# A change to a kernel

A Trainium2 kernel in raw Bass. Each change is traced through the code before it is run; then its result is given, and at the end why.

## The inputs

From the reference program:

~~~python
D_MODEL = 1024
BATCH = 1
SEQ = 256
DEPTH = 2
N_A_LAYERS = DEPTH // 2
N_B_LAYERS = DEPTH - N_A_LAYERS
SSM_EXPAND = 2
D_INNER = SSM_EXPAND * D_MODEL
SSM_HEAD_DIM = 64
SSM_HEADS = D_INNER // SSM_HEAD_DIM
SSM_GROUPS = 4
SSM_STATE = 128
CONV_WIDTH = 4
CHUNK = 256
CONV_DIM = D_INNER + 2 * SSM_GROUPS * SSM_STATE
SSM_IN_DIM = D_INNER + CONV_DIM + SSM_HEADS
MLA_HEADS = 16
QK_NOPE = 64
QK_ROPE = 32
V_HEAD = 64
Q_LORA = 384
KV_LORA = 256
ROPE_BASE = 10000.0
Q_BLOCK = 128
MLA_IN_DIM = Q_LORA + MLA_HEADS * V_HEAD
EPS = 1e-6
MIX_WIDTH = D_MODEL
ATT_WIDTH = MIX_WIDTH // 2
FOURIER_WIDTH = MIX_WIDTH - ATT_WIDTH
N_HEADS = 8
HEAD_DIM = ATT_WIDTH // (2 * N_HEADS)
V_HEAD_DIM = 2 * HEAD_DIM
N_FGROUPS = 4
FGROUP_DIM = FOURIER_WIDTH // N_FGROUPS
IN_COLS = 3 * ATT_WIDTH + FOURIER_WIDTH
D_FF = ((8 * D_MODEL + 3 * 256 - 1) // (3 * 256)) * 256
LN_EPS = 1e-5
SUBLN_EPS = 1e-5
ALPHA = (2.0 * DEPTH) ** 0.25
BETA = (8.0 * DEPTH) ** -0.25
LAMBDA_STD = 0.1
def setup_inputs(seed=0):
    out = dict(first_inputs(seed))
    for name, value in second_inputs(seed + 1).items():
        if name != "x":
            out[name + "_2"] = value
    return out
def setup_inputs(seed=0):
    import zlib
    import numpy as np
    out = dict(_drawn_inputs(seed))
    spreads = {}
    factors = {'g_pre': 4.7,
     'ssm_conv_b': 4.995,
     'ssm_g_out': 7.182,
     'kv_g_in': 8.0,
     'kv_g_latent': 8.0,
     'mla_g_q': 8.0,
     'g_final': 5.251,
     'ln_in_g_2': 5.166,
     'ln_in_b_2': 3.84,
     'lam_params_2': 2.725,
     'subln_g_2': 40.258,
     'b_f_2': 35.855,
     'ln1_g_2': 3.946,
     'ln1_b_2': 3.719,
     'ln2_g_2': 3.865,
     'ln2_b_2': 10.217}
    for name, (base, spread) in spreads.items():
        noise = np.random.default_rng([zlib.crc32(name.encode()), seed]).standard_normal(out[name].shape)
        drawn = base * np.exp(spread * noise) if base else spread * noise
        out[name] = __import__('jax').numpy.asarray(drawn.astype(out[name].dtype))
    for name, factor in factors.items():
        out[name] = (out[name] * factor).astype(out[name].dtype)
    return out
~~~

## The kernel

This version passes the check below. Parts that the changes do not touch are left out, as marked.

~~~python
import math
from contextlib import ExitStack
import numpy as np
import concourse.bass as bass
from concourse import mybir
F32 = mybir.dt.float32
F32R = mybir.dt.float32r
I32 = mybir.dt.int32
ACT = mybir.ActivationFunctionType
ALU = mybir.AluOpType
AX = mybir.AxisListType.X
P = 128
S = 256
T = S // P
D = 1024
KT = D // P
DEPTH = 2
D_INNER, SSM_HEADS, SSM_GROUPS, SSM_STATE, SSM_HD = 2048, 32, 4, 128, 64
CONV_DIM, CONV_W = D_INNER + 2 * SSM_GROUPS * SSM_STATE, 4
HPG = SSM_HEADS // SSM_GROUPS
GW = D_INNER // SSM_GROUPS
MH, NOPE, ROPE, VH = 16, 64, 32, 64
QKD = NOPE + ROPE
# ... lines 24 to 30 left out
D_FF = 2816
LN_EPS = 1e-5
ALPHA = (2.0 * DEPTH) ** 0.25
# ... lines 34 to 38 left out
FF_UNITS = D_FF // S
# ... lines 40 to 97 left out
def fill_plan():
# ... lines 99 to 111 left out
    for l in range(DEPTH):
# ... lines 113 to 118 left out
        plan += [(("ff", l, j), "v") for j in range(FF_UNITS)]
# ... lines 120 to 132 left out
for _name, _w in (("conv_w", 24 * CONV_W), ("conv_b", 24), ("g_pre0", KT), ("g_pre1", KT),
                  ("g_out", 16), ("kv_g", KT), ("g_lat", 2), ("g_q", 3), ("b_f", DEPTH * 4),
                  ("subln", DEPTH * 2)):
# ... lines 136 to 138 left out
for _name, _w in (("a_log", 32), ("dt_bias", 32), ("d_skip", 32), ("lam", DEPTH * 4 * HD)):
    ROW[_name] = (ROW_W, ROW_W + _w)
    ROW_W += _w
def build(nc, x, wstream, tables, vecs, rows, pos, wsmall, wf, params, out):
    with ExitStack() as ctx:
        def sb(name, shape, dt=F32):
            return ctx.enter_context(nc.sbuf_tensor(name, shape, dt))
        def sem(name):
            return ctx.enter_context(nc.semaphore(name))
# ... lines 148 to 154 left out
        res = sb("res", [P, T, D])
# ... lines 156 to 159 left out
        par = sb("par", [P, 2, 2, D])
        ones = sb("ones", [P, P])
        neghalf = sb("neghalf", [P, 16])
# ... lines 163 to 177 left out
        def acc_bank(n, t, b):
            return X[t] if n in (2, 4) and b == 1 else G[2 * b + t]
# ... lines 180 to 188 left out
        def scal(n):
            at[0] += n
            assert at[0] <= 960
            return small[:, at[0] - n:at[0]]
        ssq = scal(2 * 16)
        rstd = scal(2 * 16)
        acoef = scal(32)
        dt = scal(64)
        dta = scal(64)
        sp = [scal(64) for _ in range(5)]
        clx = small[:, at[0] - 320:at[0] - 192].rearrange("p (t r h) -> p t r h", t=T, r=2)
        ncl, ex, earg = sp[2], sp[3], sp[4][:, 0:32]
        lamv = scal(16)
        krope = scal(2 * ROPE)
        nmax = scal(4)
        psm, prc = sp[0][:, 0:2 * MH], sp[0][:, 2 * MH:4 * MH]
        dsum = scal(2 * 2 * NH)
        drc = scal(4 * NH)
# ... lines 207 to 214 stand in the diff
        cbm = arena[:, 8192:9728].rearrange("p (g c) -> p g c", g=SSM_GROUPS)
        bct = arena[:, 9728:11776].rearrange("p (k c) -> p k c", k=8)
        mring = arena[:, 9728:9728 + MR * S].rearrange("p (r c) -> p r c", r=MR)
        xer = arena[:, 11264:12288].rearrange("p (r c) -> p r c", r=2)
        dxr = par[:, 1].rearrange("p r (t c) -> p r t c", t=T)
# ... lines 220 to 224 left out
        junk = arena[:, 8192:10240].rearrange("p (t c) -> p t c", t=T)
# ... lines 226 to 252 left out
        xsum = arena[:, 2048:4096].rearrange("p (t c) -> p t c", t=T)
# ... lines 254 to 267 left out
        sq_done = sem("sq_done")
        rs_done = sem("rs_done")
# ... lines 270 to 284 left out
        acc_psum, acc_read, lead_t0 = sem("acc_psum"), sem("acc_read"), sem("lead_t0")
# ... lines 286 to 295 left out
        ds_psum, ds_max, dp_done, da_done = sem("ds_psum"), sem("ds_max"), sem("dp_done"), sem("da_done")
        do_psum, do_ss, do_rs, do_done = sem("do_psum"), sem("do_ss"), sem("do_rs"), sem("do_done")
        f_full, f_copied, fy_hi, fy_lo = sem("f_full"), sem("f_copied"), sem("fy_hi"), sem("fy_lo")
        f_fold, cw_done = sem("f_fold"), sem("cw_done")
# ... lines 300 to 306 stand in the diff
        N_X, N_Y, N_H, N_CKV, N_CQ, N_F = 0, 1, 5, 6, 7, 8
        class Splitter:
            def __init__(self, eng, one):
                self.eng, self.one, self.n = eng, one, 0
            def until(self, name, ahead=AHEAD):
                while self.n < min(UNIT[name] + 1 + ahead, NU):
                    self.one(self.n)
                    self.n += 1
# ... lines 315 to 323 left out
        def _(sp):
# ... lines 325 to 327 left out
            for t in range(T):
                sp.dma_start(res[:, t, :], x[t * P:(t + 1) * P, :]).then_inc(x_in[t], 16)
# ... lines 330 to 344 left out
            last = 2 * DEPTH
            for t in range(T):
                for b in range(2):
                    sp.wait_ge(ln_done, 2 * T * last + 2 * t + b + 1)
                    c = slice(b * 512, (b + 1) * 512)
                    sp.dma_start(out[t * P:(t + 1) * P, c], res[:, t, c]).then_inc(out_sent, 16)
            sp.wait_ge(out_sent, 16 * 2 * T)
        @block.tensor
        def _(pe):
# ... lines 354 to 365 left out
            def tile_products(name, t, ah, al, kts, nks, width, banks, first, last):
# ... lines 367 to 371 left out
                for i, k in enumerate(kts):
                    h_ = ah[:, k, t * P:(t + 1) * P]
                    l_ = al[:, k, t * P:(t + 1) * P]
                    st = first and i == 0
                    if t == 0:
                        rest_ready(name, (i + 1) * width)
                    for b in range(nb):
                        c = slice(b * cw, (b + 1) * cw)
                        pe.matmul(banks[b][:, 0:cw], h_, wh[:, i, c], start=st, stop=False,
# ... lines 381 to 658 left out
            def acc_units(stage, names, ah_of, first_wait, skew, between):
# ... lines 660 to 691 left out
            def turn_tile_when(name, t):
                n = 2 * name[1] + (0 if name[0] == "h" else 1)
                turn_tile(name, t, lambda b: pe.wait_ge(ln_done, 2 * T * n + 2 * t + b + 1))
            def h1_turn(t):
                turn_tile(("h1",), t, lambda b: pe.wait_ge(acc_read, 2 * t + b + 1))
# ... lines 697 to 872 left out
            def lead_units(names, fills, banks, acc):
                for t in range(T):
                    pe.wait_ge(acc_read, 4 * acc + 2 * (t + 1))
# ... lines 876 to 884 left out
            for l in range(DEPTH):
                def v_products(i, t):
                    wait_emptied(pe, FILL["h", l, t, i])
                    return tile_products(("vu", l, i), t, ahi, alo, range(4 * i, 4 * i + 4), 4, 512, [G[2 + t]],
                                         i == 0, i == 1)
                pe.wait_ge(acc_read, 4 * (1 + 2 * l) + 2)
# ... lines 891 to 1007 left out
                def w_o_half(i, t, b):
                    pe.wait_ge(fy_lo, NG * l + (2 if i == 2 and b == 0 else 4))
                    mm = half_products(("w_o", l, i), t, b, bhi, blo, (2 * i, 2 * i + 1),
                                       acc_bank(2 + 2 * l, t, b), i == 2, False)
# ... lines 1012 to 1032 left out
                acc_tail(2 + 2 * l, [None] * 2 + [(("w_o", l, i), (2 * i, 2 * i + 1), o_ready(i)) for i in range(2)], 2,
                         lambda n: (bhi, blo), {(1, 1, 3): lambda: turn_tile_when(("hm", l), 0)})
                pe.wait_ge(ds_max, 2 * NH * (l + 1))
                lead_units([("gu", l, j, i) for j in range(2) for i in range(2)], ("hm", l),
                           [[X[0], X[1]], [G[0], G[1]]], 2 + 2 * l)
                def gate_up(j):
                    for i in range(2):
                        if i == 0:
                            pe.wait_ge(gu_done, T * (FF_UNITS * l + max(j, 3) - (j == 2) * 2))
                        streamed(("gu", l, j, i), ahi, alo, range(4 * i, 4 * i + 4), 4, 512,
                                 [[X[0]], [X[1]]], i == 0, i == 1)
                def ff_turn(j):
                    pe.wait_ge(gu_done, T * (FF_UNITS * l + j + 1))
# ... lines 1046 to 1050 left out
                for j in range(2, FF_UNITS):
                    gate_up(j)
                    ff_turn(j - 1)
                    if j < FF_UNITS - 1:
                        if j == 2:
                            pe.wait_ge(acc_read, 4 * (3 + 2 * l))
                        name, kts = down(j - 2)
                        wait_emptied(pe, FILL["ff", l, j - 2])
                        streamed(name, bhi, blo, kts, 2, D, [[G[0], G[2]], [G[1], G[3]]], j == 2, False)
                def last_ready(d):
                    def ready():
                        wait_emptied(pe, FILL["ff", l, d])
                    return ready
# ... lines 1064 to 1070 stand in the diff
            step = [0]
            def link(ins):
                step[0] += 1
                ins.then_inc(act_step, 1)
                act.wait_ge(act_step, step[0])
            def split_one(u):
# ... lines 1077 to 1082 left out
                if UNITS[u] in GAINED:
                    for gain, g, c0, w in GAINED[UNITS[u]]:
                        c = slice(c0, c0 + w)
                        ins = act.activation(whi[:, u % SPL, c], raw[:, u % RAW, c], ACT.Identity,
                                             scale=vcol(gain, g))
# ... lines 1088 to 1092 left out
            def load_par(k):
# ... lines 1094 to 1097 left out
                if k > 2:
                    act.wait_ge(ln_done, 2 * T * (k - 2))
                act.dma_start(par[:, k % 2, 0:n, :], params[r, :].partition_broadcast(P)
# ... lines 1101 to 1104 left out
            def squares(n, src, width, wait=None, between=None, scale=None):
                if n:
                    act.wait_ge(sq_done, T * squared[0])
                squared[0] += 1
                for t in range(T):
                    if wait:
                        wait(t)
                    act.activation(junk[:, t, 0:width], src(t), ACT.Square,
                                   scale=scale(t) if scale else 1.0,
# ... lines 1114 to 1119 stand in the diff
                bank = bank_of(f)
                if gain is None:
                    ins = act.copy(dst[:, k0:k0 + n, :], bank[:, 0:n * S].rearrange("p (k c) -> p k c", k=n))
                else:
                    for d_, k_, g_, i_ in [(dst, k0, *gain)] + (also or []):
                        for k in range(n):
                            ins = act.activation(d_[:, k_ + k, :], bank[:, k * S:(k + 1) * S],
                                                 ACT.Identity, scale=vcol(g_, i_ + k))
                ins.then_inc(tp_hi, 1)
            def tile_hi(name, t):
                for b in range(2):
                    f = FILL[(*name, t, b)]
                    act.wait_ge(tp_full, f + 1)
                    act.copy(ahi[:, 4 * b:4 * b + 4, t * P:(t + 1) * P],
                             TP[f % 2].rearrange("p (k c) -> p k c", k=4)).then_inc(tp_hi, 1)
            squares(N_X, lambda t: res[:, t, :], D, lambda t: act.wait_ge(x_in[t], 16))
# ... lines 1136 to 1140 left out
            for k in range(KT):
                f = FILL["x", k // 2]
                act.wait_ge(tp_full, f + 1)
                act.activation(ahi[:, k, :], bank_of(f)[:, k % 2 * S:(k % 2 + 1) * S], ACT.Identity,
                               scale=vcol("g_pre0", k)).then_inc(x_hi, 1)
# ... lines 1146 to 1149 left out
            def dt_exps():
# ... lines 1151 to 1153 left out
                act.activation(sp[1], sp[0], ACT.Exp, scale=-1.0).then_inc(dt_exp, 1)
            def angles():
                act.wait_ge(trig_pre, 1)
                act.activation(trig[:, 5, :, :], trig[:, 2, :, :], ACT.Sin)
                act.activation(trig[:, 3, :, :], trig[:, 2, :, :], ACT.Sin, scale=0.5).then_inc(trig_sin, 1)
                act.wait_ge(lam_pre, 1)
                act.activation(lamv[:, 4:8], lamv[:, 0:4], ACT.Exp).then_inc(lam_exp, 1)
            def last_taps(i):
                made(act, ("bc", i) if i < 4 else ("xs", i - 4))
                for n in (2 * i, 2 * i + 1):
# ... lines 1164 to 1166 left out
                    act.activation(conv[:, n % 4, :], conv_src(n), ACT.Identity,
                                   bias=vcol("conv_b", ct), scale=vcol("conv_w", CONV_W * ct + 3)
                                   ).then_inc(tap_done, 1)
            def conv_silu(n):
                act.wait_ge(conv_done, n + 1)
                if n < 8:
                    dst = bct[:, n, :]
                else:
# ... lines 1175 to 1177 left out
                    dst = xsf[:, i % 2, n % 2, :]
                act.activation(dst, conv[:, n % 4, :], ACT.Silu).then_inc(conv_act, 1)
# ... lines 1180 to 1208 left out
            def decays(p):
                act.wait_ge(bounded, p + 1)
                bank = X[p % 2]
                for j in range(2):
                    h = 2 * p + j
                    for t in range(T):
                        e_ = bank[:, j * S + t * P:j * S + (t + 1) * P]
                        ins = act.activation(e_, e_, ACT.Exp, bias=ncl[:, t * 32 + h:t * 32 + h + 1])
# ... lines 1217 to 1267 left out
            def row_scale(t):
                return rstd[:, 2 * N_H + t:2 * N_H + t + 1]
            tile_hi(("h1",), 0)
            split.until(("cq", 1), 0)
            squares(N_H, lambda t: res[:, t, :], D, lambda t: act.wait_ge(acc_read, 2 * (t + 1)),
                    lambda t: tile_hi(("h1",), 1) if t == 1 else None)
            split.until(("gate", 0), 0)
            act.wait_ge(rs_done, T * (N_H + 1))
# ... lines 1276 to 1285 left out
            act.wait_ge(sq_done, T * squared[0])
            for t in range(T):
                act.activation(gb[:, t, 0:512], X[t], ACT.Silu, scale=row_scale(t)).then_inc(gate_done, 1)
# ... lines 1289 to 1316 left out
            def mla_exp(h):
                act.wait_ge(s_max, h + 1)
                r, m = smr[:, h % 2, :], nmax[:, 2 * (h % 2):2 * (h % 2) + 2]
                act.activation(r[:, 0:S], r[:, 0:S], ACT.Exp, bias=m[:, 1:2], scale=-1.0,
                               accum_out=psm[:, MH + h:MH + h + 1])
                act.activation(r[:, S:S + P], r[:, S:S + P], ACT.Exp, bias=m[:, 0:1], scale=-1.0,
                               accum_out=psm[:, h:h + 1]).then_inc(p_done, 1)
# ... lines 1324 to 1329 left out
            for h in range(MH):
# ... lines 1331 to 1347 left out
                if h == 7:
                    act.wait_ge(half_done, T)
                    for t in range(T):
                        part_ready(("gate", 3), t, 6)
                        act.activation(gb[:, t, 512:1024], G[2 + t], ACT.Tanh, scale=half_scale[:, t:t + 1]
                                       ).then_inc(gate_tanh, 1)
                if h in A_SPLITS:
                    split.until(A_SPLITS[h], 0)
            halves_hi(("o", 3), ahi, 6)
            def load_wf(l):
# ... lines 1358 to 1376 stand in the diff
                    act.copy(cw[:, q, :], X[q]).then_inc(cw_done, 1)
                act.activation(wfs, X[1], ACT.Identity, scale=-1.0).then_inc(cw_done, 1)
                if l == 0:
# ... lines 1380 to 1383 left out
                def qk_out(i):
                    made(act, ("qk", l, i))
                    bank = G[QK_ORDER.index(i) % 2]
                    if i < 2:
                        for j in range(2):
                            ins = act.activation(qkt[:, 2 * i + j, :], bank[:, j * S:(j + 1) * S], ACT.Identity,
                                                 scale=const("q_scale")[:, 2 * i + j:2 * i + j + 1])
# ... lines 1391 to 1397 left out
                def probs(n):
# ... lines 1399 to 1401 left out
                    for t in range(T):
                        s_ = (h * 2 + c) * T + t
                        ins = act.activation(dpr[:, h % 2, c, t, :], dsr[:, n % 2, t, :], ACT.Exp,
                                             bias=m[:, t:t + 1], scale=-1.0,
                                             accum_out=dsum[:, s_:s_ + 1])
                    ins.then_inc(dp_done, 1)
                def fourier_out(kind, g):
# ... lines 1409 to 1414 left out
                    else:
                        act.activation(bhi[:, 4 + g, :], FB[g][:, 0:S], ACT.Identity,
                                       bias=vcol("b_f", 4 * l + g)).then_inc(fy_hi, 1)
# ... lines 1418 to 1425 left out
                for h in range(NH + 1):
# ... lines 1427 to 1434 left out
                    if h == 5:
                        made(act, ("vu", l, 3))
# ... lines 1437 to 1447 left out
                    for kind, g in fourier_steps(h):
                        fourier_out(kind, g)
                split.until(("gu", l, 0, 0), 0)
# ... lines 1451 to 1457 stand in the diff
                    load_par(4)
                    load_wf(1)
                def stage_split(name):
                    split.until(name, min(AHEAD, UNIT["down", l, FF_UNITS - 1] - UNIT[name]))
                for j in range(FF_UNITS):
                    stage_split(("gu", l, j, 1))
                    made(act, ("gu", l, j, 1))
                    if j >= 2:
                        act.wait_ge(gu_done, T * (FF_UNITS * l + j - 1))
# ... lines 1467 to 1469 left out
                    stage_split(("gu", l, j + 1, 1) if j + 1 < FF_UNITS else ("down", l, j - 1))
                    if j >= 4:
                        made(act, ("down", l, j - 4))
# ... lines 1473 to 1478 stand in the diff
            def link(ins):
                step[0] += 1
                ins.then_inc(dve_step, 1)
                dve.wait_ge(dve_step, step[0])
            def split_one(u):
                dve.wait_ge(w_hi, u + 1)
                if UNITS[u] in GAINED:
                    for gain, g, c0, w in GAINED[UNITS[u]]:
                        c = slice(c0, c0 + w)
                        ins = dve.scalar_tensor_tensor(wlo[:, u % SPL, c], raw[:, u % RAW, c],
                                                       vcol(gain, g), whi[:, u % SPL, c].bitcast(F32),
                                                       ALU.mult, ALU.subtract)
# ... lines 1491 to 1495 left out
                dve.tensor_tensor(wlo[:, u % SPL, c], raw[:, u % RAW, c],
                                  whi[:, u % SPL, c].bitcast(F32), ALU.subtract).then_inc(w_lo_v, 1)
                if u == 1 or u >= UNIT[WHOLE_FROM]:
# ... lines 1499 to 1501 left out
                    dve.tensor_tensor(wlo[:, u % SPL, c], raw[:, u % RAW, c],
                                      whi[:, u % SPL, c].bitcast(F32), ALU.subtract).then_inc(w_lo_p, 1)
            split = Splitter(dve, split_one)
            def halves_lo(name, hi, lo, k0, gain=None, n=2, also=None):
# ... lines 1506 to 1508 left out
                if gain is None:
                    ins = dve.tensor_tensor(lo[:, k0:k0 + n, :],
                                            bank[:, 0:n * S].rearrange("p (k c) -> p k c", k=n),
                                            hi[:, k0:k0 + n, :].bitcast(F32), ALU.subtract)
                else:
                    for h_, l_, k_, g_, i_ in [(hi, lo, k0, *gain)] + (also or []):
                        for k in range(n):
                            ins = dve.scalar_tensor_tensor(
                                l_[:, k_ + k, :], bank[:, k * S:(k + 1) * S], vcol(g_, i_ + k),
                                h_[:, k_ + k, :].bitcast(F32), ALU.mult, ALU.subtract)
                ins.then_inc(tp_v, 1)
            def scale_rows(n, dst, src):
                for t in range(T):
                    dve.wait_ge(rs_done, T * n + t + 1)
                    for b in range(2):
                        c = slice(b * 512, (b + 1) * 512)
                        dve.tensor_scalar(dst(t)[:, c], src(t)[:, c], rstd[:, 2 * n + t:2 * n + t + 1], None,
                                          ALU.mult).then_inc(xn_done, 1)
            dve.memset(ones[:, :], 1.0)
            dve.memset(neghalf[:, :], -0.5).then_inc(const_set, 1)
            scale_rows(N_X, lambda t: xn[:, t, :], lambda t: res[:, t, :])
# ... lines 1530 to 1533 left out
            for k in range(KT):
                f = FILL["x", k // 2]
                dve.wait_ge(x_hi, 2 * (k // 2) + 2)
                ins = dve.scalar_tensor_tensor(alo[:, k, :], bank_of(f)[:, k % 2 * S:(k % 2 + 1) * S],
                                               vcol("g_pre0", k), ahi[:, k, :].bitcast(F32), ALU.mult,
                                               ALU.subtract)
                ins.then_inc(x_lo, 1)
            def trig_first():
# ... lines 1542 to 1549 left out
                link(dve.tensor_scalar(turns, ang, 1.0 / (2 * math.pi), magic, ALU.mult, ALU.add))
                link(dve.tensor_scalar(turns, turns, magic, None, ALU.subtract))
# ... lines 1552 to 1554 left out
                link(dve.scalar_tensor_tensor(red, turns, -c1, ang, ALU.mult, ALU.add))
                link(dve.scalar_tensor_tensor(red, turns, -c2, red, ALU.mult, ALU.add))
                link(dve.scalar_tensor_tensor(red, turns, -c3, red, ALU.mult, ALU.add))
                dve.tensor_scalar(red, red, math.pi, -math.pi, ALU.min, ALU.max).then_inc(trig_pre, 1)
            def lam_first():
                lp = rowv("lam").rearrange("p (l f k) -> p l f k", l=DEPTH, f=4)
                for l in range(DEPTH):
                    for c in range(2):
                        link(dve.tensor_tensor(osq[:, 0:HD], lp[:, l, 2 * c, :], lp[:, l, 2 * c + 1, :],
                                               ALU.mult))
                        link(dve.tensor_reduce(lamv[:, 2 * l + c:2 * l + c + 1], osq[:, 0:HD], AX, ALU.add))
                dve.tensor_copy(lamv[:, 12:13], lamv[:, 0:1]).then_inc(lam_pre, 1)
            def trig_second():
                dve.wait_ge(trig_sin, 1)
                link(dve.tensor_tensor(trig[:, 4, :, :], trig[:, 3, :, :], trig[:, 3, :, :], ALU.mult))
                dve.tensor_scalar(trig[:, 4, :, :], trig[:, 4, :, :], -2.0, 1.0, ALU.mult, ALU.add
                                  ).then_inc(trig_done, 1)
                dve.wait_ge(lam_exp, 1)
                for l in range(DEPTH):
# ... lines 1574 to 1609 left out
            def convolve(i):
                dve.wait_ge(tap_done, 2 * i + 2)
                for k in (2, 1, 0):
                    for n in (2 * i, 2 * i + 1):
# ... lines 1614 to 1616 left out
                        acc = conv[:, n % 4, 3 - k:S]
# ... lines 1618 to 1675 left out
            def carry(g):
# ... lines 1677 to 1683 left out
                dve.tensor_tensor(dxr[:, g % 2, 1, :], bank, dxr[:, g % 2, 1, :], ALU.add).then_inc(int_read, 1)
                dve.wait_ge(int_read, g + 1)
            def y_out(g):
                dve.wait_ge(y_head, (g + 1) * HPG)
                b = YB[g % 2]
                for t in range(T):
                    dve.tensor_tensor(xsb[:, t, g * GW:(g + 1) * GW], b[t], dxr[:, g % 2, t, :], ALU.add
# ... lines 1691 to 1716 left out
            def norm_y(g):
                c = slice(g * GW, (g + 1) * GW)
                for t in range(T):
                    dve.wait_ge(rs_done, T * (N_Y + g) + t + 1)
                    n = 2 * (N_Y + g) + t
                    dve.tensor_scalar(zb[:, t, c], zb[:, t, c], rstd[:, n:n + 1], None, ALU.mult
# ... lines 1723 to 1739 left out
            norm_y(3)
            y_lo(2)
            y_lo(3)
            split.until(("ssm_out", 4))
# ... lines 1744 to 1757 stand in the diff
                    dve.wait_ge(tp_hi, HI_COUNT[f])
                    a = (slice(None), slice(4 * b, 4 * b + 4), slice(t * P, (t + 1) * P))
                    dve.tensor_tensor(alo[a], TP[f % 2].rearrange("p (k c) -> p k c", k=4),
                                      ahi[a].bitcast(F32), ALU.subtract).then_inc(tp_v, 1)
            for b in range(2):
                add_half(0, 0, b, ("ssm_out", 7), 1.0, res)
            add_half(0, 1, 0, ("ssm_out", 7), 1.0, res)
            tile_lo(("h1",), 0)
            add_half(0, 1, 1, ("ssm_out", 7), 1.0, res)
# ... lines 1767 to 1769 left out
            def row_scale(t):
                return rstd[:, 2 * N_H + t:2 * N_H + t + 1]
            trig_second()
            for t in range(T):
                dve.wait_ge(rs_done, T * N_CKV + t + 1)
                n = 2 * N_CKV + t
                dve.tensor_scalar(cn[:, t, :], G[t][:, 0:KV_LORA], row_scale(t), rstd[:, n:n + 1], ALU.mult,
                                  ALU.mult).then_inc(cn_done, 1)
            split.until(("gate", 1), 0)
            for t in range(T):
                dve.wait_ge(rs_done, T * N_CQ + t + 1)
                n = 2 * N_CQ + t
                dve.tensor_scalar(qn[:, t, :], G[2 + t][:, 0:Q_LORA], row_scale(t), rstd[:, n:n + 1], ALU.mult,
# ... lines 1783 to 1798 left out
            def rotate(xa, xb_, t, heads):
# ... lines 1800 to 1806 left out
                dve.tensor_tensor(xa, xa, a, ALU.subtract)
                return dve.tensor_tensor(xb_, xb_, b, ALU.add)
# ... lines 1809 to 1830 left out
            scale = QKD ** -0.5
            def mla_max(h):
# ... lines 1833 to 1836 left out
                for c, m in ((slice(0, S), 1), (slice(S, S + P), 0)):
                    ins = dve.tensor_tensor_reduce(r[:, c], X[h % 2][:, c], const("causal")[:, c],
                                                   -scale, BIG, ALU.add, ALU.min, nm[:, m:m + 1])
# ... lines 1840 to 1851 left out
            def gate_second(t):
                dve.wait_ge(gate_tanh, t + 1)
                c = gb[:, t, 512:1024]
                dve.scalar_tensor_tensor(c, c, 1.0, G[2 + t], ALU.add, ALU.mult).then_inc(gate_done, 1)
# ... lines 1856 to 1887 left out
                if h - 1 in A_SPLITS:
                    split.until(A_SPLITS[h - 1], 0)
            shares(3)
# ... lines 1891 to 1918 stand in the diff
            def gained_half(t, b):
# ... lines 1920 to 1937 stand in the diff
            gained_half(0, 0)
            gained_half(0, 1)
            first_variance(0)
# ... lines 1941 to 1949 left out
            split.until(("vu", 0, 1), 0)
            dscale = HD ** -0.5
            for l in range(DEPTH):
# ... lines 1953 to 1956 left out
                made(dve, ("vu", l, 1))
# ... lines 1958 to 1960 left out
                def scores_max(n):
# ... lines 1962 to 1965 left out
                    for t in range(T):
                        ins = dve.tensor_tensor_reduce(
                            dsr[:, n % 2, t, :], X[n % 2][:, t * S:(t + 1) * S],
                            const("dist")[:, t * S:(t + 1) * S], -dscale * 2.0 ** -(h + 1), BIG, ALU.add, ALU.min,
                            nmax[:, 2 * (n % 2) + t:2 * (n % 2) + t + 1])
                    ins.then_inc(ds_max, 1)
                def combine(h):
# ... lines 1973 to 1979 left out
                    for t in range(T):
                        ins = dve.scalar_tensor_tensor(dar[:, h % 2, t, :], dpr[:, h % 2, 1, t, :],
                                                       cf[:, t:t + 1], dpr[:, h % 2, 0, t, :],
                                                       ALU.mult, ALU.add)
                    ins.then_inc(da_done, 1)
                def fourier_lo(g):
                    dve.wait_ge(fy_hi, NG * l + g + 1)
                    dve.scalar_tensor_tensor(blo[:, 4 + g, :], FB[g][:, 0:S], vcol("b_f", 4 * l + g),
                                             bhi[:, 4 + g, :].bitcast(F32), ALU.add, ALU.subtract
# ... lines 1989 to 2005 left out
                for t in range(T):
# ... lines 2007 to 2012 left out
                    dve.tensor_reduce(oss[:, NH * t:NH * t + NH], osq.rearrange("p (h w) -> p h w", w=VD),
                                      AX, ALU.add).then_inc(do_ss, 1)
# ... lines 2015 to 2022 left out
                for i in range(2):
                    split.until(("gu", l, 0, i), 0)
                n, acc, out_unit = 1 + 2 * l, 2 + 2 * l, ("w_o", l, 1)
# ... lines 2026 to 2038 stand in the diff
                split.until(("gu", l, 1, 1), 0)
                tile_lo(("hm", l), 1)
                def stage_split(name):
                    split.until(name, min(AHEAD, UNIT["down", l, FF_UNITS - 1] - UNIT[name]))
                for j in range(FF_UNITS):
                    stage_split(("gu", l, j, 1))
                    if j >= 2:
                        dve.wait_ge(tp_full, FILL["ff", l, j - 2] + 1)
                    for t in range(T):
                        dve.wait_ge(gu_silu, T * (FF_UNITS * l + j) + t + 1)
# ... lines 2049 to 2051 left out
                    stage_split(("gu", l, j + 1, 1) if j + 1 < FF_UNITS else ("down", l, j - 1))
# ... lines 2053 to 2055 left out
                n, acc, out_unit = 2 + 2 * l, 3 + 2 * l, ("down", l, FF_UNITS - 1)
                more = l + 1 < DEPTH
                if more:
                    split.until(("vu", l + 1, 0), 0)
# ... lines 2060 to 2073 stand in the diff
                    split.until(("vu", l + 1, 1), 0)
                else:
# ... lines 2076 to 2082 stand in the diff
        def _(pool):
            step = [0]
            def link(ins):
                step[0] += 1
                ins.then_inc(pool_step, 1)
                pool.wait_ge(pool_step, step[0])
            def split_one(u):
# ... lines 2090 to 2097 left out
                pool.tensor_tensor(wlo[:, u % SPL, c], raw[:, u % RAW, c],
                                   whi[:, u % SPL, c].bitcast(F32), ALU.subtract).then_inc(w_lo_p, 1)
            split = Splitter(pool, split_one)
            def root(n, width, tiles=range(T)):
                for t in tiles:
                    pool.wait_ge(sq_done, T * n + t + 1)
                    c = slice(2 * n + t, 2 * n + t + 1)
# ... lines 2105 to 2116 stand in the diff
            pool.wait_ge(wsm_in, 16)
            link(pool.tensor_copy(wst[:, :, 0:32], wsm))
            pool.tensor_tensor(wst[:, :, 32:64], wsm, wst[:, :, 0:32].bitcast(F32),
                               ALU.subtract).then_inc(ws_done, 1)
# ... lines 2121 to 2158 left out
            root(N_H, D)
            root(N_CKV, KV_LORA)
            root(N_CQ, Q_LORA)
            for t in range(T):
# ... lines 2163 to 2169 stand in the diff
                    a = oss[:, NH * t:NH * t + NH]
                    link(pool.tensor_scalar(a, a, 1.0 / VD, LN_EPS, ALU.mult, ALU.add))
                    pool.tensor_tensor(ors[:, NH * t:NH * t + NH], a, neghalf[:, 0:NH], ALU.pow
                                       ).then_inc(do_rs, 1)
                root_ln(1 + 2 * l)
                root_ln(2 + 2 * l)
# ... lines 2176 to 2205 left out
def kernel(**inputs):
# ... lines 2207 to 2209 left out
    def tiles(w, k0, nk, c0, nc_):
# ... lines 2211 to 2215 left out
    for n, name in enumerate(UNITS):
        kind, i = name[0], name[-1]
        if kind in ("bc", "xs"):
            a = tiles(w_in, 0, 8, D_INNER + (D_INNER if kind == "bc" else 0) + 256 * i, 256)
        elif kind == "z":
            a = tiles(w_in, 4 * (i % 2), 4, 512 * (i // 2), 512)
        elif kind == "ssm_out":
            a = tiles(g["ssm_w_out"][0], 2 * i, 2, 0, D)
        elif kind == "ckv":
            a = tiles(g["kv_w_down"], 0, 8, 0, KV_LORA)
        elif kind == "cq":
            a = np.concatenate([tiles(mla_in, 4 * i, 4, 0, Q_LORA).reshape(P, 4, Q_LORA),
                                tiles(g["kv_w_down"], 4 * i, 4, KV_LORA, ROPE).reshape(P, 4, ROPE)],
                               2).reshape(P, -1)
        elif kind == "gate":
            a = tiles(mla_in, 4 * (i % 2), 4, Q_LORA + 512 * (i // 2), 512)
        elif kind == "kv_up":
            a = tiles(g["kv_w_up"], 0, 2, D * i, D)
        elif kind == "uq":
            a = tiles(g["mla_w_uq"][0], 0, 3, 512 * i, 512)
        elif kind == "mla_out":
            a = tiles(g["mla_w_out"][0], 2 * i, 2, 0, D)
        elif kind == "qk":
            a = tiles(g["w_in_2"][name[1]], 0, 8, 256 * i, 256)
        elif kind == "vu":
            a = tiles(g["w_in_2"][name[1]], 4 * (i % 2), 4, 1024 + 512 * (i // 2), 512)
        elif kind == "w_o":
            a = tiles(g["w_o_2"][name[1]], 2 * i, 2, 0, D)
        elif kind == "gu":
            _, l, j, i = name
            both = [tiles(g["w_gu_2"][l], 4 * i, 4, c + 256 * j, 256).reshape(P, 4, 256)
                    for c in (0, D_FF)]
            a = np.concatenate(both, 2).reshape(P, UW)
        else:
            a = tiles(g["w_down_2"][name[1]], 2 * i, 2, 0, D)
# ... lines 2251 to 2262 left out
    wsmall = tiles(w_in, 0, 8, D_INNER + CONV_DIM, 32).reshape(P, 8, 32)
    wf = g["w_f_2"].transpose(2, 0, 1, 3)
    params = np.stack([g["g_final"], g["ln_in_g_2"], g["ln_in_b_2"]]
                      + [g[n][l] for l in range(DEPTH)
# ... lines 2267 to 2283 left out
~~~

## The check

Each version is built for the chip and then run in the instruction-level simulator with its race detector on. The run must end, and the outputs must be finite and agree with the reference within bounds. A version can fail by a data race, a semaphore race, a deadlock, NaN or inf, wrong values, a read of memory that it has not written, or a refusal by the build. The simulator fills memory that was never written with NaN and refuses most reads of bytes that still belong to an earlier tile.

## Change 1, to the kernel above

~~~diff
--- before.py
+++ after.py
@@ -207,8 +207,10 @@
         dcf = scal(2 * 2)
         oss = scal(2 * NH)
         ors = scal(2 * NH)
-        bst = scal(24)
-        mv = scal(4)
+        lsum = scal(2 * T)
+        nmean = scal(T)
+        nmean_s = scal(T)
+        lvar = scal(T)
         half_scale = scal(T)
         zb = arena[:, 0:4096].rearrange("p (t c) -> p t c", t=T)
         xsb = arena[:, 4096:8192].rearrange("p (t c) -> p t c", t=T)
@@ -300,7 +302,7 @@
         lam_exp = sem("lam_exp")
         lam_pre = sem("lam_pre")
         lam_done = sem("lam_done")
-        ln_mv, ln_rs, ln_done = sem("ln_mv"), sem("ln_rs"), sem("ln_done")
+        ln_mean, ln_var, ln_rs, ln_done = sem("ln_mean"), sem("ln_var"), sem("ln_rs"), sem("ln_done")
         gu_silu, gu_done = sem("gu_silu"), sem("gu_done")
         out_sent = sem("out_sent")
         block = ctx.enter_context(nc.Block())
@@ -1064,7 +1066,7 @@
                 tail = [(*down(d), last_ready(d)) for d in range(FF_UNITS - 3, FF_UNITS)]
                 between = {(0, 1, FF_UNITS - 3): lambda: ff_turn(FF_UNITS - 1)}
                 if l + 1 < DEPTH:
-                    between[1, 1, FF_UNITS - 3] = lambda: turn_tile_when(("h", l + 1), 0)
+                    between[1, 1, FF_UNITS - 2] = lambda: turn_tile_when(("h", l + 1), 0)
                 acc_tail(3 + 2 * l, [None] * (FF_UNITS - 3) + tail, FF_UNITS - 3, lambda n: (bhi, blo), between)
         @block.scalar
         def _(act):
@@ -1114,6 +1116,12 @@
                                    accum_out=ssq[:, 2 * n + t:2 * n + t + 1]).then_inc(sq_done, 1)
                     if between:
                         between(t)
+            def ln_square(n, t):
+                act.wait_ge(ln_mean, T * n + t + 1)
+                if T * n + t:
+                    act.wait_ge(ln_var, T * n + t)
+                act.activation(junk[:, t, :], xsum[:, t, :], ACT.Square, scale=D ** -0.5,
+                               bias=nmean_s[:, t:t + 1], accum_out=lvar[:, t:t + 1]).then_inc(ln_var, 1)
             def halves_hi(name, dst, k0, gain=None, n=2, also=None):
                 f = FILL[name]
                 act.wait_ge(tp_full, f + 1)
@@ -1358,19 +1366,24 @@
                 act.dma_start(wfs, wf[:, l, :, :].rearrange("p g c -> p (g c)")).then_inc(wf_in, 16)
             act.wait_ge(q_rope, 3 * T)
             load_wf(0)
-            def first_hi():
-                split.until(("vu", 0, 1), 0)
-                tile_hi(("h", 0), 0)
+            def first_norm(t):
+                ln_square(0, t)
+                if t == 0:
+                    tile_hi(("h", 0), 0)
+                    split.until(("vu", 0, 1), 0)
             split.until(("vu", 0, 0), 0)
             squares(N_F, lambda t: res[:, t, :], D, lambda t: act.wait_ge(acc_read, 4 + 2 * (t + 1)),
-                    lambda t: first_hi() if t == 0 else None)
+                    first_norm)
             dscale = HD ** -0.5
             for l in range(DEPTH):
                 if l:
                     split.until(("vu", l, 0), 0)
+                    ln_square(2 * l, 0)
                     tile_hi(("h", l), 0)
                     split.until(("vu", l, 1), 0)
                 split.until(("qk", l, 0), 0)
+                if l:
+                    ln_square(2 * l, 1)
                 tile_hi(("h", l), 1)
                 for q in range(2):
                     act.wait_ge(f_fold, 2 * l + q + 1)
@@ -1451,7 +1464,10 @@
                 for j in range(2):
                     halves_hi(("do", l, j), bhi, 2 * j, ("subln", 2 * l))
                 split.until(("gu", l, 0, 1), 0)
+                ln_square(1 + 2 * l, 0)
                 tile_hi(("hm", l), 0)
+                split.until(("gu", l, 1, 0), 0)
+                ln_square(1 + 2 * l, 1)
                 split.until(("gu", l, 1, 1), 0)
                 tile_hi(("hm", l), 1)
                 if l == 0:
@@ -1473,6 +1489,8 @@
                     halves_hi(("ff", l, j), bhi, 2 * (j % 4))
                     if j >= 2:
                         stage_split(("down", l, j - 2))
+            for t in range(T):
+                ln_square(2 * DEPTH, t)
         @block.vector
         def _(dve):
             step = [0]
@@ -1744,14 +1762,14 @@
             trig_first()
             lam_first()
             split.until(("cq", 0), 0)
-            def add_half(n, t, b, name, scale, dst):
+            def add_half(n, t, b, name, scale, dst, total=None):
                 if (t, b) == (1, 1):
                     made(dve, name)
                 else:
                     dve.wait_ge(acc_psum, 3 * n + 2 * t + b + 1)
                 c = slice(b * 512, (b + 1) * 512)
-                dve.scalar_tensor_tensor(dst[:, t, c], res[:, t, c], scale, acc_bank(n, t, b), ALU.mult, ALU.add
-                                         ).then_inc(acc_read, 1)
+                dve.scalar_tensor_tensor(dst[:, t, c], res[:, t, c], scale, acc_bank(n, t, b), ALU.mult, ALU.add,
+                                         accum_out=total).then_inc(acc_read, 1)
             def tile_lo(name, t):
                 for b in range(2):
                     f = FILL[(*name, t, b)]
@@ -1891,28 +1909,27 @@
             for t in range(T):
                 gate_o(3, t)
             halves_lo(("o", 3), ahi, alo, 6)
-            def half_stats(t, b):
-                st = bst.rearrange("p (t b s) -> p t b s", t=T, b=2)
-                return dve.bn_stats(st[:, t, b, :], xsum[:, t, b * 512:(b + 1) * 512])
+            def row_sum(t, b):
+                return lsum[:, 2 * t + b:2 * t + b + 1]
             def norm_half(n, t, b, name):
-                add_half(n, t, b, name, ALPHA, xsum)
-                dve.wait_ge(acc_read, 4 * n + 2 * t + b + 1)
-                ins = half_stats(t, b)
-                if b == 1:
-                    link(ins)
-            def variance(n, t, eps):
-                st = bst.rearrange("p (t b s) -> p t b s", t=T, b=2)
-                link(dve.bn_aggr(mv[:, 2 * t:2 * t + 2], st[:, t, :, :]))
-                dve.tensor_scalar(mv[:, 2 * t + 1:2 * t + 2], mv[:, 2 * t + 1:2 * t + 2], eps, None, ALU.add
-                                  ).then_inc(ln_mv, 1)
+                add_half(n, t, b, name, ALPHA, xsum, row_sum(t, b))
+            def mean(t):
+                for dst, f in ((nmean_s, -D ** -1.5), (nmean, -1.0 / D)):
+                    ins = dve.tensor_scalar(dst[:, t:t + 1], row_sum(t, 0), row_sum(t, 1), f, ALU.add, ALU.mult)
+                    if dst is nmean_s:
+                        ins.then_inc(ln_mean, 1)
+                link(ins)
+            def variance(acc, t):
+                dve.wait_ge(acc_read, 4 * acc + 2 * t + 2)
+                mean(t)
             def centre(n, t):
-                link(dve.scalar_tensor_tensor(xsum[:, t, :], xsum[:, t, :], mv[:, 2 * t:2 * t + 1],
-                                              par[:, (n + 1) % 2, 0, :], ALU.subtract, ALU.mult))
+                link(dve.scalar_tensor_tensor(res[:, t, :], xsum[:, t, :], nmean[:, t:t + 1],
+                                              par[:, (n + 1) % 2, 0, :], ALU.add, ALU.mult))
             def stretch(n, t):
                 dve.wait_ge(ln_rs, T * n + t + 1)
                 for b in range(2):
                     c = slice(b * 512, (b + 1) * 512)
-                    dve.scalar_tensor_tensor(res[:, t, c], xsum[:, t, c], rstd[:, 30 + t:31 + t],
+                    dve.scalar_tensor_tensor(res[:, t, c], res[:, t, c], rstd[:, 30 + t:31 + t],
                                              par[:, (n + 1) % 2, 1, c], ALU.mult, ALU.add).then_inc(ln_done, 1)
             def params_ready(k):
                 dve.wait_ge(par_in[k % 2], 16 * (k // 2 + 1))
@@ -1920,18 +1937,14 @@
                 add_half(1, t, b, ("mla_out", 3), 1.0, res)
                 dve.wait_ge(acc_read, 4 + 2 * t + b + 1)
                 c = slice(b * 512, (b + 1) * 512)
-                ins = dve.tensor_tensor(xsum[:, t, c], res[:, t, c], par[:, 0, 0, c], ALU.mult)
+                ins = dve.scalar_tensor_tensor(xsum[:, t, c], res[:, t, c], 1.0, par[:, 0, 0, c], ALU.mult, ALU.mult,
+                                               accum_out=row_sum(t, b))
                 if b == 1:
                     ins.then_inc(r_final, 1)
                     dve.wait_ge(r_final, t + 1)
-                else:
-                    link(ins)
-                ins = half_stats(t, b)
-                if b == 1:
-                    link(ins)
             def first_variance(t):
+                mean(t)
                 dve.wait_ge(rs_done, T * N_F + t + 1)
-                variance(0, t, ssq[:, 2 * N_F + t:2 * N_F + t + 1])
             params_ready(0)
             params_ready(1)
             split.until(("vu", 0, 0), 0)
@@ -2026,13 +2039,13 @@
                 params_ready(n + 1)
                 norm_half(acc, 0, 0, out_unit)
                 norm_half(acc, 0, 1, out_unit)
-                variance(n, 0, LN_EPS)
+                variance(acc, 0)
                 centre(n, 0)
                 stretch(n, 0)
                 norm_half(acc, 1, 0, out_unit)
                 tile_lo(("hm", l), 0)
                 norm_half(acc, 1, 1, out_unit)
-                variance(n, 1, LN_EPS)
+                variance(acc, 1)
                 centre(n, 1)
                 split.until(("gu", l, 1, 0), 0)
                 stretch(n, 1)
@@ -2060,14 +2073,14 @@
                 params_ready(n + 1)
                 norm_half(acc, 0, 0, out_unit)
                 norm_half(acc, 0, 1, out_unit)
-                variance(n, 0, LN_EPS)
+                variance(acc, 0)
                 centre(n, 0)
                 if more:
                     stretch(n, 0)
                     norm_half(acc, 1, 0, out_unit)
                     tile_lo(("h", l + 1), 0)
                     norm_half(acc, 1, 1, out_unit)
-                    variance(n, 1, LN_EPS)
+                    variance(acc, 1)
                     centre(n, 1)
                     stretch(n, 1)
                     tile_lo(("h", l + 1), 1)
@@ -2076,7 +2089,7 @@
                     stretch(n, 0)
                     norm_half(acc, 1, 0, out_unit)
                     norm_half(acc, 1, 1, out_unit)
-                    variance(n, 1, LN_EPS)
+                    variance(acc, 1)
                     centre(n, 1)
                     stretch(n, 1)
         @block.gpsimd
@@ -2105,12 +2118,11 @@
                     link(pool.tensor_scalar(ssq[:, c], ssq[:, c], 1.0 / width, EPS, ALU.mult, ALU.add))
                     pool.tensor_tensor(rstd[:, c], ssq[:, c], neghalf[:, 0:1], ALU.pow
                                        ).then_inc(rs_done, 1)
-            def root_ln(n, tiles=range(T)):
+            def root_ln(n, tiles=range(T), eps=LN_EPS):
                 for t in tiles:
-                    pool.wait_ge(ln_mv, T * n + t + 1)
-                    c = slice(30 + t, 31 + t)
-                    pool.tensor_tensor(rstd[:, c], mv[:, 2 * t + 1:2 * t + 2], neghalf[:, 0:1], ALU.pow
-                                       ).then_inc(ln_rs, 1)
+                    pool.wait_ge(ln_var, T * n + t + 1)
+                    pool.scalar_tensor_tensor(rstd[:, 30 + t:31 + t], lvar[:, t:t + 1], eps, neghalf[:, 0:1],
+                                              ALU.add, ALU.pow).then_inc(ln_rs, 1)
             pool.wait_ge(const_set, 1)
             root(N_X, D)
             split.until(("bc", 0), 1)
@@ -2163,7 +2175,8 @@
                 pool.wait_ge(sq_done, T * N_F + t + 1)
                 a = ssq[:, 2 * N_F + t:2 * N_F + t + 1]
                 pool.tensor_scalar(a, a, LN_EPS / D, LN_EPS * EPS, ALU.mult, ALU.add).then_inc(rs_done, 1)
-                root_ln(0, (t,))
+                pool.wait_ge(rs_done, T * N_F + t + 1)
+                root_ln(0, (t,), a)
             for l in range(DEPTH):
                 for t in range(T):
                     pool.wait_ge(do_ss, T * l + t + 1)
~~~

### Trace

1. Hunks in order.
 - Scalars: `bst` (24) and `mv` (4) leave. `lsum` (4), `nmean`, `nmean_s` and `lvar` (2 each) come: 28 columns become 10.
 - Semaphores: `ln_mv` is replaced by `ln_mean` and `ln_var`.
 - PE: the turn of `("h", l+1)` tile 0 moves from key `FF_UNITS - 3` to `FF_UNITS - 2`.
 - ACT: `ln_square` writes `junk[:, t, :]` and `lvar`, and reads `xsum` and `nmean_s`. It is called for n=0 inside `squares(N_F)`, per layer, and at the end.
 - DVE: `add_half` and `gained_half` gain `accum_out`, `mean` replaces the bn ops, and `centre` writes `res`.
 - Pool: `root_ln` uses `scalar_tensor_tensor` with `lvar` and `eps`, plus one added `rs_done` wait.

2. Is the arithmetic right? With s the row sum, `nmean_s` = -s·D^-1.5 and the activation computes (x·D^-0.5 - s·D^-1.5)², whose sum is the variance. `nmean` = -s/D, and `centre` uses ALU.add. Pool computes (var+eps)^-0.5. For n=0, eps is `a` = ssq·LN_EPS/D + LN_EPS·EPS, as before. Values hold.

3. Are the operands legal? DVE `mean` takes one [P,1] pointer and one immediate. ACT takes a [P,1] bias and an immediate scale, which the Trainium skill's ScalarE page allows. Pool's operands are all SBUF. Its two-op form with pow shows no printed bar; Pool already runs pow in `tensor_tensor`.

4. Are the row sums complete before `mean`? In `variance(acc, t)` the wait is `acc_read >= 4*acc + 2*t + 2`. For acc 2, t=0 that is 10, reached by both halves. In `gained_half`, b=1 increments `r_final` and waits t+1. b=0 has no increment of its own, but it is earlier in the same FIFO. The old `half_stats` for b=0 relied on the same later increment. `nmean` is linked, and `nmean_s` carries `ln_mean`, which ACT waits for.

5. Counts: `ln_mean` rises once per (n, t), in order, on DVE. n=0,t=0 gives 1; n=2,t=1 gives 6; n=4,t=1 gives 10. ACT waits `T*n+t+1` = 1, 6 and 10. `ln_var` has the same ten increments, and Pool's waits match. ACT's call order is 0,0; 0,1; 1,0; 1,1; 2,0; 2,1; 3,0; 3,1; 4,0; 4,1. No count is skipped.

6. `centre` now writes `res` before `ln_rs`. Who still reads `res`? For n=0, ACT's `squares(N_F)` reads `res[:, t, :]`. DVE's `first_variance(t)` still waits `rs_done >= T*N_F+t+1`, which follows `sq_done`. For later n, `add_half` reads of `res` finish by the `acc_read` wait. PE's earlier turns of `res` precede the products feeding this accumulation. `xsum` is no longer overwritten by `centre`, so ACT may read it alongside. Its next write comes after `stretch`, which waits `ln_rs`, which waits `ln_var`. Closed.

7. Are `lvar` and `nmean_s` overwritten early? The `lvar[:, t]` write for n+1 waits `ln_mean` n+1. On DVE that comes after `stretch(n, t)`'s wait on `ln_rs`, hence after Pool's read of `lvar`. `nmean_s` likewise follows ACT's read. Closed.

8. Does ACT form a cycle now that norms pass through it?
 - Start: ACT splits `("vu",0,0)`, squares tile 0, waits `ln_mean` 1, then `tile_hi`. DVE gives `ln_mean` before waiting for `rs_done`. No cycle.
 - `hm`: ACT splits `gu(l,1,0)` before `ln_square(.,1)`. DVE issues `mean(1)` before its own split of that unit. `lead_units` holds four gu units for tile 0 before tile 1, and the old ACT code already split `gu(l,1,1)` before `tile_hi(.,1)`, so slots suffice.
 - `h`, l=1: `qk` is split before `ln_square(2,1)`. The old code also split it before `tile_hi(("h",1),1)`, so the split slot is free by then. The raw ring depth is not printed.
 - The PE turn moves one unit later, giving ACT's `vu` split more freed slots. No cycle appears from printed lines.

9. `junk` is `arena[:, 8192:10240]`. Who wrote `junk[:, t, :]` before `ln_square`? For n=0, `squares(N_F)` runs `act.activation(junk[:, t, 0:width], ...)` with width D, incrementing `sq_done`. It then calls `between(t)` = `first_norm(t)`, whose first action is `ln_square(0, t)`, writing the same 1024 columns. Which waits lie between? `act.wait_ge(ln_mean, 1)` at t=0, and no `ln_var` wait because `T*n+t` is 0.

10. Could `ln_mean >= 1` imply that the squares write finished? DVE reaches `mean(0)` after `gained_half(0,0)` and `(0,1)`, which need PE products, `acc_read` and `r_final`. DVE waits on `rs_done` for N_F only after `mean(0)`. Pool's chain from `sq_done` therefore enters DVE after the increment, so `ln_mean` carries nothing about this `sq_done`.

11. The same at t=1: ACT waits `ln_mean >= 2` and `ln_var >= 1`. DVE's `mean(1)` follows `rs_done >= T*N_F+1`, covering tile 0's square only. The `junk[:, 1, :]` write of squares again has no completion wait before its overwrite.

12. Does queue order on ACT close it? The Trainium skill calls ScalarE a strict FIFO, which orders issue; its VectorE page warns that the pipeline is no visibility fence on that engine. The code itself waits for exactly this reuse: `squares` begins with `if n: act.wait_ge(sq_done, T * squared[0])`, although it writes distinct `ssq` columns. `squared[0]` has counted this call, yet `ln_square` never waits on `sq_done`. The pair stays unordered by any semaphore.

13. Is `junk` free in the later layers? `ln_square(1+2l, 0)` runs while PE still reads `bhi`/`blo` in `w_o`. Whether those lie in 8192:10240 is in lines left out; this cannot be settled.

14. Weighing: values, counts and waits for progress hold. The unclosed place is the write after write on `junk[:, t, :]` between `squares(N_F)` and `ln_square(0, t)`, present on every schedule. The remaining doubt is whether the detector counts two ACT writes as ordered by the queue; the `sq_done` wait in `squares` argues against that. The forecast is a data race at the first normalisation.

Verdict before the run: it fails with a data race (chance of passing: 36 in 100).

### Result

The version was refused by the build.

~~~text
ValueError: I-9556: Engine Pool is invalid for TensorScalarPtr instruction. Must be DVE. A scalar_tensor_tensor runs only on the Vector engine (DVE), and the compiler refuses the program. Use nc.vector.scalar_tensor_tensor
  line 2294, in kernel: build(nc, *args)
  line 2095, in build: @block.gpsimd
  line 2179, in _: root_ln(0, (t,), a)
  line 2124, in root_ln: pool.scalar_tensor_tensor(rstd[:, 30 + t:31 + t], lvar[:, t:t + 1], eps, neghalf[:, 0:1],
~~~

## Trying a fix

The build names Pool for a `TensorScalarPtr` instruction and says that `scalar_tensor_tensor` runs only on DVE. Line 2179 calls `root_ln(0, (t,), a)`, and line 2124 inside it issues `pool.scalar_tensor_tensor`, which the change put in place of a Pool `tensor_tensor` with pow. Step 3 let that form through. Pool has to add eps and take the power in two ordered instructions of kinds it already runs: `tensor_scalar` with two immediates for `LN_EPS`, `tensor_tensor` for the column `a`, then the old pow. That keeps the root on Pool. The other printed calls of `scalar_tensor_tensor` are on `dve`. One separate hazard, from steps 9 to 12, is closed too: `ln_square(0, t)` overwrites `junk[:, t, :]` without waiting for the square's `sq_done`.

~~~diff
--- before.py
+++ after.py
@@ -1368,4 +1368,5 @@
             load_wf(0)
             def first_norm(t):
+                act.wait_ge(sq_done, T * N_F + t + 1)
                 ln_square(0, t)
                 if t == 0:
@@ -2122,6 +2123,11 @@
                 for t in tiles:
                     pool.wait_ge(ln_var, T * n + t + 1)
-                    pool.scalar_tensor_tensor(rstd[:, 30 + t:31 + t], lvar[:, t:t + 1], eps, neghalf[:, 0:1],
-                                              ALU.add, ALU.pow).then_inc(ln_rs, 1)
+                    v = lvar[:, t:t + 1]
+                    if n:
+                        link(pool.tensor_scalar(v, v, 1.0, eps, ALU.mult, ALU.add))
+                    else:
+                        link(pool.tensor_tensor(v, v, eps, ALU.add))
+                    pool.tensor_tensor(rstd[:, 30 + t:31 + t], v, neghalf[:, 0:1], ALU.pow
+                                       ).then_inc(ln_rs, 1)
             pool.wait_ge(const_set, 1)
             root(N_X, D)
~~~

Both Pool forms appear elsewhere on this engine, and `link` orders the sum before the power. `lvar` is now rewritten in place, but the next ACT write follows `stretch`, which waits for `ln_rs`. The new wait asks for 17 and 18 on `sq_done`, each reached by the square just issued, so it adds no cycle. What remains is `junk` in later layers, where its columns may still be in use by left-out lines, and the order of splits. A pass is more likely than not. Chance of passing: 66 in 100.

The patched version passed the check.

The run confirms that the build accepts the two Pool forms and that the check passes; the patched version was not run on a chip. The patch cures the fault for the check and gives up only the fused instruction. The `sq_done` wait was not tested alone, so its need is unproven. "Pool has to add eps" is too strong: DVE can add eps, as it did in `variance` before the change.

## Why change 1 failed

The deciding rule comes from the build's message: `scalar_tensor_tensor` is an instruction of the Vector engine only. Operand memory, shape and values play no part. Before the change DVE added eps in `variance`, and Pool took only the power with a plain `tensor_tensor`. The missing `sq_done` order on `junk` has no bearing on the refusal.

On a chip. The build refuses this version, so no program exists and nothing reaches a chip.

The trace in hindsight. Step 3 went wrong. It closed the Pool operand check with "Its two-op form with pow shows no printed bar; Pool already runs pow in `tensor_tensor`". That took the ALU operation and the absence of a bar as proof that the instruction is legal on the engine. In the printed code every other `scalar_tensor_tensor` is issued on `dve`, while the printed Pool arithmetic uses `tensor_copy`, `tensor_tensor` and `tensor_scalar`. The added call was the only one of its kind on `pool`, which called for an engine check.

Steps 9 to 12 found that no wait orders the square of `squares(N_F)` before that of `ln_square(0, t)` on `junk`. The patched version adds that wait in `first_norm`, so it does not have this gap. No run shows whether the detector would have reported it.

To carry over. When a change gives an engine a kind of instruction that it did not run before, check that this instruction exists on that engine, not only that its operands and ALU operations are legal there. A `scalar_tensor_tensor` is accepted on the Vector engine only.
